# A change to a kernel

A Trainium2 kernel in raw Bass. Each change is traced through the code before it is run; then its result is given, and at the end why.

## The inputs

From the reference program:

~~~python
D_MODEL = 1024
BATCH = 1
SEQ = 512
DEPTH = 2
N_MIXERS = 2
GDN_HEADS = 8
GDN_DK = 128
GDN_DV = 128
GDN_CONV = 4
GDN_CHUNK = 64
GDN_IN = 2 * GDN_HEADS * GDN_DK + 2 * GDN_HEADS * GDN_DV + 2 * GDN_HEADS
DSA_HEADS = 16
DSA_QK_DIM = 64
DSA_V_DIM = 64
DSA_Q_LORA = 256
DSA_KV_LORA = 256
IDX_HEADS = 8
IDX_DIM = 64
TOPK_MAX = 256
Q_BLOCK = 128
DSA_IN = DSA_Q_LORA + DSA_KV_LORA + IDX_DIM + IDX_HEADS
FFN_HIDDEN = -(-8 * D_MODEL // (3 * 256)) * 256
NORM_EPS = 1e-6
L2_EPS = 1e-6
kernel_name = "hybrid_gdn_dsa_sandwich_adaln_trunk"
~~~

The reference program's inputs, by name, type and shape:

~~~text
x: float32 [1, 512, 1024]
c: float32 [1, 1024]
ada_w: float32 [2, 1024, 6144]
ada_b: float32 [2, 6144]
norm_g: float32 [2, 4, 1024]
ffn_w_in: float32 [2, 1024, 5632]
ffn_w_out: float32 [2, 2816, 1024]
gdn_w_in: float32 [1, 1024, 4112]
gdn_conv_w: float32 [1, 4, 3072]
gdn_a_log: float32 [1, 8]
gdn_dt_bias: float32 [1, 8]
gdn_norm_g: float32 [1, 128]
gdn_w_out: float32 [1, 1024, 1024]
dsa_w_in: float32 [1, 1024, 584]
dsa_q_norm_g: float32 [1, 256]
dsa_kv_norm_g: float32 [1, 256]
dsa_w_uq: float32 [1, 256, 1024]
dsa_w_uk: float32 [1, 16, 64, 256]
dsa_w_uv: float32 [1, 16, 256, 64]
dsa_w_qidx: float32 [1, 256, 512]
dsa_kidx_ln_g: float32 [1, 64]
dsa_kidx_ln_b: float32 [1, 64]
dsa_w_out: float32 [1, 1024, 1024]
~~~

## The kernel

This version passes the check below. Parts that the changes do not touch are left out, as marked.

~~~python
from contextlib import ExitStack
import concourse.bass as bass
from concourse import mybir
F32 = mybir.dt.float32
F32R = mybir.dt.float32r
ALU = mybir.AluOpType
ACT = mybir.ActivationFunctionType
AX_X = mybir.AxisListType.X
P = 128
BIG = 1.0e30
TAKEN = -3.0e38
EPS = 1e-6
class Chain:
    def __init__(self, eng, sem):
        self.eng, self.sem, self.n, self.turns = eng, sem, 0, None
# ... lines 16 to 43 left out
def over_heads(square, n=4):
    return square.unsqueeze(1).to_broadcast([P, n, square.shape[-1]])
def along(cols, m=P):
    return cols.unsqueeze(2).to_broadcast([P, cols.shape[-1], m])
def build_trunk(nc, x, c, ada_w, ada_b, norm_g, ffn_w_in, ffn_w_out,
# ... lines 49 to 51 left out
    _, S, D = x.shape
    DC = D // P
    NB = S // P
# ... lines 55 to 76 left out
    with ExitStack() as ctx:
# ... lines 78 to 100 left out
        ident = fixed("ident", [P, P])
        ones = fixed("ones", [P, P])
# ... lines 103 to 106 left out
        VEC = DC + 8 * DC + 1 + 2 * LC
        vec_t = fixed("vec_t", [P, VEC])
# ... lines 109 to 112 left out
        mod = fixed("mod", [P, 96])
        c_act = fixed("c_act", [P, DC])
        coef = fixed("coef", [P, 2, 4, DC])
# ... lines 116 to 119 left out
        x_t = fixed("x_t", [P, NB, D])
        eu = fixed("eu", [P, NB * H, P], at=x_at)
        small_at = place[0]
        diag = fixed("diag", [P, NB, P])
# ... lines 124 to 127 left out
        row_rinv = fixed("row_rinv", [P, 2, NB])
# ... lines 129 to 135 left out
        h_hi = fixed("h_hi", [P, DC, S], F32R)
        h_lo = fixed("h_lo", [P, DC, S], F32R)
# ... lines 138 to 147 left out
        h_raw = fixed("h_raw", [P, DC, S], at=h_base + 16384)
# ... lines 149 to 237 left out
        ps = ctx.enter_context(nc.psum_tensor("ps", [P, 8, S], F32))
        sems = {}
        def sem(name):
            if name not in sems:
                sems[name] = ctx.enter_context(nc.semaphore(name))
            return sems[name]
        raw_in = [sem(f"raw_in{i}") for i in range(2)]
        vec_in, x_in = sem("vec_in"), sem("x_in")
        hi_done, lo_done, tile_done = sem("hi_done"), sem("lo_done"), sem("tile_done")
        ada_here = [sem(f"ada_here{i}") for i in range(2)]
        ada_late = [sem(f"ada_late{i}") for i in range(2)]
        ada_used, ada_mm = sem("ada_used"), sem("ada_mm")
# ... lines 250 to 253 left out
        def f32(t):
            return t.bitcast(F32)
# ... lines 256 to 259 left out
        def shift(layer, k, d):
            at = layer * 48 + k * DC + d
            return mod[:, at:at + 1]
        SQ_BASE = [0, 2]
        def load_quad(sp, q, src_a, src_b, kc=8):
            for side, src in enumerate((src_a, src_b)):
                if not (isinstance(q, int) and q == 0):
                    sp.wait_ge(lo_done, q * 4 - 2 + 2 * side)
                if isinstance(src, list):
                    for dst, part, signal in src:
                        sp.dma_start(dst, part).then_inc(signal, 16)
                else:
                    sp.dma_start(raw[side][:, 0:kc, :], src).then_inc(raw_in[side], 16)
        def slab_here(j):
            if not isinstance(j, int) or j > 3:
                return ada_late
            return ada_here if j < 2 else [sem(f"slab_here{j}")] * 2
        def slab_place(j):
            return early_slab[j] if isinstance(j, int) and j in (2, 3) else ada_in
        def load_ada(sp, layer, jj):
            j = jj + 12 * layer
            src = ada_w[layer].rearrange("(b k p) n -> b p k n", b=2, p=P)
            for b in range(2):
                if not (isinstance(j, int) and j < 4 and j != 1):
                    if isinstance(j, int) and j == 1:
                        sp.wait_ge(ada_used, 1 + b)
                    else:
                        sp.wait_ge(ada_used, j * 2 - 1 + b)
                sp.dma_start(slab_place(j)[b][:, :, :], src[b][:, :, bass.ds(jj * 512, 512)])\
                    .then_inc(slab_here(j)[b], 16)
        def rows(w):
            return w.rearrange("(k p) n -> p k n", p=P)
        def act_split(act, q, s, kc=8, src=None, dst=None, free=None):
            act.wait_ge(raw_in[s // 2], q * 16 + 16)
            if free is not None:
                act.wait_ge(*free)
            elif not (isinstance(q, int) and q == 0):
                act.wait_ge(tile_done, q * 4 + s - 3)
            nc.scalar.activation(split_tile(w_hi, s, kc) if dst is None else dst(w_hi),
                                 raw_tile(s, kc) if src is None else src, ACT.Copy).then_inc(hi_done, 1)
        def split(eng, ops, q, s, kc=8, src=None, dst=None):
            eng.wait_ge(hi_done, q * 4 + s + 1)
            lo, hi = (split_tile(w, s, kc) if dst is None else dst(w) for w in (w_lo, w_hi))
            ops.tensor_tensor(lo, raw_tile(s, kc) if src is None else src, f32(hi),
                              ALU.subtract).then_inc(lo_done, 1)
        def dve_split(dve, q, s, kc=8, src=None, dst=None):
            split(dve, nc.vector, q, s, kc, src, dst)
        def pe_tile(pe, q, s, r_hi, r_lo, kc=8, before=None, ready=None, to=None):
            pe.wait_ge(lo_done, q * 4 + s + 1)
# ... lines 309 to 311 left out
            out_ = ps[:, s if to is None else to, :]
# ... lines 313 to 319 left out
        def pe_first_tokens(pe, q, m, tiles):
            part = slice(0, 2 * P)
            for s in tiles:
# ... lines 323 to 325 left out
                elif s >= 2:
# ... lines 327 to 329 left out
                for k in range(DC):
                    nc.tensor.matmul(ps[:, s, part], hi[:, k, :], h_hi[:, k, part], start=k == 0, stop=False,
                                     skip_group_check=True)
                    nc.tensor.matmul(ps[:, s, part], hi[:, k, :], h_lo[:, k, part], start=False, stop=False,
                                     skip_group_check=True)
        FIRST_TILES = [((0, 1, 2), (3,)), ((0, 1, 2, 3), ()), ((0, 1, 2), ())]
        def pe_last_tokens(pe, q, m, tiles):
            part, h = slice(2 * P, 4 * P), OUT_H[m]
            for s in tiles:
                pe.wait_ge(lo_done, q * 4 + s + 1)
                hi, lo = split_tile(w_hi, s), split_tile(w_lo, s)
                for k in range(DC):
                    if s == 0:
                        pe.wait_ge(sem("h_rounded"), 8 * h + 7 + (k >= 4))
                    nc.tensor.matmul(ps[:, s, part], hi[:, k, :], h_hi[:, k, part], start=False, stop=False,
                                     skip_group_check=True)
                    if k < DC - 1:
                        nc.tensor.matmul(ps[:, s, :], lo[:, k, :], h_hi[:, k, :], start=False, stop=False,
                                         skip_group_check=True)
            for s in tiles:
                hi, lo = split_tile(w_hi, s), split_tile(w_lo, s)
                for k in range(DC):
                    if s == 0:
                        pe.wait_ge(sem("h_made"), 8 * h + 7 + (k >= 4))
                    nc.tensor.matmul(ps[:, s, part], hi[:, k, :], h_lo[:, k, part], start=False, stop=False,
# ... lines 355 to 379 stand in the diff
                        ready(k)
                    last = product(s, k)
                last.then_inc(tile_done, 1)
                if after:
                    after(s)
        def ada_turn(j):
            return (0, 2, 1, 3)[j] if isinstance(j, int) and j < 4 else j
        def ada_sum(j):
            return tmp[:, 0, :] if isinstance(j, int) and j == 3 else ada_acc
        def dve_ada(dve, ch, j, quarter):
            b = quarter // 2
            if quarter % 2 == 0:
                if isinstance(j, int) and j < 4:
                    dve.wait_ge(slab_here(j)[b], (16, 32, 32, 32)[j])
                else:
                    dve.wait_ge(ada_late[b], j * 16 - 48)
            for k in (quarter % 2 * 2, quarter % 2 * 2 + 1):
                cc = c_act[:, 4 * b + k:4 * b + k + 1]
                if b == 0 and k == 0:
                    ins = nc.vector.tensor_scalar(ada_sum(j)[:, :], slab_place(j)[b][:, k, :], cc, None, ALU.mult)
# ... lines 400 to 406 stand in the diff
                    ch(ins)
        def dve_ada_beside(dve, ch, j, s, first=None, early=False):
            if s == 1 and not (isinstance(j, int) and j == first):
                dve_ada_out(dve, ch, j - 1)
            for quarter in (((), (0, 1, 2), (3,), ()) if early else ((), (0,), (1,), (2, 3)))[s]:
                dve_ada(dve, ch, j, quarter)
        def pe_ada(pe, j):
            pe.wait_ge(ada_used, ada_turn(j) * 2 + 2)
            at = 4 if isinstance(j, int) and j == 3 else 0
            if not isinstance(j, int) or j > 3:
                for n in range(4):
                    last = nc.tensor.transpose(ps[:, 7, n * P:(n + 1) * P], ada_acc[:, n * P:(n + 1) * P], ident[:, :])
# ... lines 419 to 427 stand in the diff
            if not isinstance(j, int) or j > 3:
                ch(nc.vector.tensor_reduce(ada_part[:, :], ps[:, 7, :].rearrange("p (n k) -> p n k", n=32), AX_X,
                                           ALU.add))
                ch(nc.vector.tensor_reduce(ada_rows[:, :], ada_part[:, :].rearrange("p (n k) -> p n k", n=4), AX_X,
                                           ALU.add))
                ch(nc.vector.tensor_tensor(mod[:, bass.ds(j * 4, 4)], ada_rows[:, :],
                                           bias_t[:, bass.ds(j * 4, 4)], ALU.add))
                return
            ch(nc.vector.tensor_tensor(mod[:, bass.ds(j * 4, 4)], ps[:, 7, at:at + 4],
                                       bias_t[:, bass.ds(j * 4, 4)], ALU.add))
        def dve_coef(dve, ch, layer, ks, d0=0, d1=DC):
            for k in ks:
                m = layer * 48 + (1, 2, 4, 5)[k] * DC
                g0 = DC + (layer * 4 + k) * DC
                ch(nc.vector.scalar_tensor_tensor(coef[:, layer, k, d0:d1], mod[:, m + d0:m + d1], 1.0,
                                                  vec_t[:, g0 + d0:g0 + d1], ALU.add, ALU.mult))
        def act_square(act, src, sq, d):
            nc.scalar.activation(sq[:, d, :], src[:, d, :], ACT.Square).then_inc(sem("sq_made"), 1)
        def pe_stat(pe, n, sq, d, chunks=DC):
            pe.wait_ge(sem("sq_made"), SQ_BASE[n] + d + 1)
            for b in range(NB):
                last = nc.tensor.matmul(ps[:, 4, b * P:(b + 1) * P], sq[:, d, b * P:(b + 1) * P], ones[:, :],
                                        start=d == 0 and b == 0, stop=d == chunks - 1,
                                        skip_group_check=True)
# ... lines 452 to 456 left out
        def dve_var(dve, n, width=D):
            dve.wait_ge(sem("stat_made"), n + 1)
            nc.vector.tensor_scalar(var[:, 0:NB], ps[:, 4, 0:NB * P:P], 1.0 / width, EPS,
                                    ALU.mult, ALU.add).then_inc(sem("row_made"), 1)
        def pool_root(pool, n):
            pool.wait_ge(sem("row_made"), 1 + 16 + n + 1)
            nc.gpsimd.tensor_tensor(rinv[:, NB * n:NB * n + NB], var[:, 0:NB], half[:, 0:NB], ALU.pow)\
                .then_inc(sem("row_root"), 1)
        def pe_bcast(pe, n):
            pe.wait_ge(sem("row_root"), 1 + 16 + n + 1)
            for b in range(NB):
                last = nc.tensor.transpose(ps[:, ROOT_BANK[n], b * P:(b + 1) * P],
                                           rinv[:, NB * n + b:NB * n + b + 1].to_broadcast([P, P]), ident[:, :])
            last.then_inc(sem("root_out"), 1)
        def act_first(act):
            act.wait_ge(x_in, 16)
# ... lines 473 to 522 stand in the diff
        OUT_H = [2, 3, 5]
        OUT_NORM = [(0, 2), (1, 0), (1, 2)]
        OUT_K = [DC, PARTS[2], DC, PARTS[2]]
        def load_out(sp, q, w, kc):
            w = rows(w)
            for q_at, k0 in ((q, 0), (q + 1, 4)):
                n = min(4, kc - k0) // 2
                if n == 1:
                    for side in range(2):
                        sp.wait_ge(lo_done, q_at * 4 - 2 + side)
                        sp.dma_start(flat(raw[0][:, :, :])[:, side * 1024:(side + 1) * 1024], w[:, k0 + side, :])\
                            .then_inc(raw_in[side], 16)
                    break
                dst = [flat(raw[side][:, :, :])[:, 0:n * 1024].rearrange("p (k n) -> p k n", n=1024)
                       for side in range(2)]
                load_quad(sp, q_at, [(dst[0], w[:, k0:k0 + n, :], raw_in[0])],
                          [(dst[1], w[:, k0 + n:k0 + 2 * n, :], raw_in[1])])
# ... lines 540 to 547 left out
        def out_split_act(act, m, q, s, free=None):
            src, dst = out_views(m, q, s)
            act_split(act, q, s, src=src, dst=dst, free=free)
        def out_split(eng, ops, m, q, s):
            src, dst = out_views(m, q, s)
            split(eng, ops, q, s, src=src, dst=dst)
        def out_hi_pool(pool, q, s):
            src, dst = out_views(2, q, s)
            pool.wait_ge(raw_in[s // 2], q * 16 + 16)
            pool.wait_ge(sem("relu_used"), 3 * IH)
            nc.gpsimd.tensor_copy(dst(w_hi), src).then_inc(hi_done, 1)
        def next_split_act(act, q, s):
            act_split(act, q, s, free=(tile_done, 4 * (q - 2) + s + 1))
# ... lines 561 to 567 stand in the diff
            last.then_inc(sem("h_mm"), 1)
        def act_cb(act, m, bank0):
            act.wait_ge(sem("h_mm"), DC + 1 if m == 0 else turn_no(m - 1, 3, 1) + 1)
            for j in range(2):
                nc.scalar.activation(CB[m][:, j * S:(j + 1) * S], ps[:, bank0 + j, :], ACT.Copy)\
                    .then_inc(sem("cb_out"), 1)
        def row(m, b, x):
            return 8 * m + 2 * b + x + (2 if m >= 2 else 0) if m < 3 else 26 + b
# ... lines 576 to 582 stand in the diff
        XS = [fixed(f"xs{m}", [P, D], at=conv_u_at if m == 0 else xs_at) for m in range(3)]
        NEXT_Q = (Q_FFN[0], Q_DSA, Q_FFN[1])
        Y_MM = [0, 20, 28, 48]
        def y_half(m, b, j):
            return ps[:, 2 * (b % 2) + j, :] if m % 2 == 0 else y_ffn[:, b, j * S:(j + 1) * S]
        def pe_turn_x(pe, m, b):
            if b >= 2:
                pe.wait_ge(sem("h_made"), 8 * OUT_H[m] + 2 * (b - 2) + 2)
            for g in range(2):
                pe.wait_ge(*((sem("x_diag"), diag_no(m, b)) if g == 0 else (sem("x_normed"), NB * m + b + 1)))
                for d in range(4):
                    last = nc.tensor.transpose(ps[:, 4 + 2 * (b % 2) + g, d * P:(d + 1) * P],
                                               XS[m][:, (4 * g + d) * P:(4 * g + d + 1) * P], ident[:, :])
                    if b == NB - 1 and g == 0 and d == 0:
                        last.then_inc(tile_done, 4)
                last.then_inc(sem("h_mm"), 1)
        def pe_out(pe, m, q, kc, s_hi, s_lo, ready=None, free=None):
            late = LATE[m]
            for b in range(NB):
                if b >= 2 and m % 2:
                    pe.wait_ge(sem("y_added"), 8 * (m // 2) + 2 * (b - 2) + 2)
                elif b >= 2:
                    pe.wait_ge(sem("row_sq"), sq_no(m, b - 2, 0) + 2)
                    pe.wait_ge(sem("y_scaled"), 8 * m + 2 * (b - 2) + 2)
                elif free:
# ... lines 608 to 614 left out
                for k in range(4):
                    if b == 0:
                        pe.wait_ge(lo_done, 4 * q + k + 1)
                        if ready:
                            ready(k)
# ... lines 620 to 625 left out
                for j in range(2):
                    for k in range(4, kc):
                        if b == 0:
                            per = 4 // (kc - 4)
                            pe.wait_ge(lo_done, 4 * q + 4 + (k - 4) * per + (per if per == 1 else j + 1))
                            if ready and j == 0:
                                ready(k)
                        if m == 0 and j == 0 and k == 4:
                            gdn_out_ready(pe, b, k)
                        last = product(k, j)
                    last.then_inc(sem("y_mm"), 1)
                if b and m < 3:
                    pe_turn_x(pe, m, b - 1)
            if m < 3:
                pe_first_tokens(pe, NEXT_Q[m], m, FIRST_TILES[m][0])
                pe_turn_x(pe, m, NB - 1)
# ... lines 642 to 648 stand in the diff
            def affine(dst, b, d):
                return nc.scalar.activation(dst[:, d, b * P:(b + 1) * P], ps[:, 4 + 2 * (b % 2), d * P:(d + 1) * P],
                                            ACT.Identity, scale=coef[:, layer, k, d:d + 1],
                                            bias=shift(layer, 3 * (k // 2), d))
            def high(b, g):
                toks, part = slice(b * P, (b + 1) * P), slice(4 * g, 4 * g + 4)
                nc.scalar.activation(h_hi[:, part, toks], h_raw[:, part, toks], ACT.Copy)\
                    .then_inc(sem("h_rounded"), 1)
            def h_first(b):
                act.wait_ge(sem("h_mm"), turn_no(m, b, 0))
                for d in range(4):
                    affine(h_raw, b, d).then_inc(sem("h_affine"), 1)
# ... lines 661 to 667 stand in the diff
                for d in range(4):
                    last = affine(h_hi, b, d)
                last.then_inc(sem("h_rounded"), 1)
                h_second(b)
            for b in range(NB):
                for j in range(2):
                    if m % 2:
                        act.wait_ge(sem("y_added"), 8 * (m // 2) + 2 * b + j + 1)
                    else:
                        act.wait_ge(sem("y_mm"), Y_MM[m] + 2 * b + j + 1)
                    act.wait_ge(sem("row_sq"), sq_no(m, b, 0) + j)
                    nc.scalar.activation(tmp[:, 2, :], y_half(m, b, j), ACT.Square, scale=D ** -0.5,
# ... lines 680 to 686 left out
                for j in range(2):
                    act.wait_ge(sem("x_made"), 2 * (NB * m + b) + j + 1)
                    act.wait_ge(sem("row_sq"), sq_no(m, b, 1) + j)
                    nc.scalar.activation(tmp[:, 2, :], x_t[:, b, j * S:(j + 1) * S], ACT.Square, scale=D ** -0.5,
# ... lines 691 to 693 left out
                act.wait_ge(sem("row_root"), row(m, b, 1) + 2)
                nc.scalar.activation(XS[m][:, S:D], x_t[:, b, S:D], ACT.Copy, scale=row_rinv[:, 1, b:b + 1])\
# ... lines 696 to 703 left out
        def dve_out(dve, m, nxt):
# ... lines 705 to 711 left out
            def scaled(b, meanwhile=None):
                if m % 2:
                    for j in range(2):
                        dve.wait_ge(sem("y_mm"), Y_MM[m] + 2 * b + j + 1)
                        nc.vector.tensor_tensor(y_half(m, b, j), y_half(m, b, j), ps[:, 2 * (b % 2) + j, :],
                                                ALU.add).then_inc(sem("y_added"), 1)
# ... lines 718 to 731 left out
                nc.vector.scalar_tensor_tensor(row_var[:, 0, b:b + 1], row_stat[:, 0, b, 0:1], EPS,
                                               row_stat[:, 0, b, 1:2], ALU.add, ALU.add).then_inc(sem("row_made"), 1)
                if meanwhile:
                    meanwhile()
                dve.wait_ge(sem("row_root"), row(m, b, 0) + 2)
                if m == 0 and b == 0:
                    dve.wait_ge(x_in, 32)
                for j in range(2):
                    dve.wait_ge(sem("y_scaled"), 8 * m + 2 * b + j + 1)
                    x_half = x_t[:, b, j * S:(j + 1) * S]
                    nc.vector.scalar_tensor_tensor(x_half, tmp[:, j, :], row_rinv[:, 0, b:b + 1], x_half,
                                                   ALU.mult, ALU.add).then_inc(sem("x_made"), 1)
            def root(b):
# ... lines 745 to 747 left out
                nc.vector.scalar_tensor_tensor(row_var[:, 1, b:b + 1], row_stat[:, 1, b, 0:1], EPS,
                                               row_stat[:, 1, b, 1:2], ALU.add, ALU.add).then_inc(sem("row_made"), 1)
                dve.wait_ge(sem("row_root"), row(m, b, 1) + 2)
                nc.vector.tensor_scalar(XS[m][:, 0:S], x_t[:, b, 0:S], row_rinv[:, 1, b:b + 1], None, ALU.mult)\
                    .then_inc(sem("x_diag"), 1)
            def h_scale(b, g):
                dve.wait_ge(sem("h_mm"), turn_no(m, b, g))
                for d in range(4):
                    nc.vector.tensor_scalar(h_raw[:, 4 * g + d, b * P:(b + 1) * P],
                                            ps[:, 4 + 2 * (b % 2) + g, d * P:(d + 1) * P],
                                            coef[:, layer, k, 4 * g + d:4 * g + d + 1],
                                            shift(layer, 3 * (k // 2), 4 * g + d),
                                            ALU.mult, ALU.add).then_inc(sem("h_scaled"), 1)
            def h_low(b, g):
# ... lines 762 to 768 stand in the diff
            for b in range(end):
                scaled(b)
                if m == 3:
                    continue
                if b:
                    h_scale(b - 1, 1)
                    h_low(b - 1, 0)
                    h_low(b - 1, 1)
# ... lines 777 to 785 left out
            dve.wait_ge(sem("h_rounded"), 8 * OUT_H[m] + 2 * end + 1)
# ... lines 787 to 793 left out
            h_here(dve, OUT_H[m], 7)
        def pool_out(pool, m):
            for b in range(NB):
                pool.wait_ge(sem("row_made"), row(m, b, 0) + 2)
                nc.gpsimd.tensor_tensor(row_rinv[:, 0, b:b + 1], row_var[:, 0, b:b + 1], half[:, 0:1], ALU.pow)\
                    .then_inc(sem("row_root"), 1)
# ... lines 800 to 802 left out
                nc.gpsimd.tensor_tensor(row_rinv[:, 1, b:b + 1], row_var[:, 1, b:b + 1], half[:, 0:1], ALU.pow)\
                    .then_inc(sem("row_root"), 1)
        def h_here(eng, m, d):
            eng.wait_ge(sem("h_made"), 8 * m + d + 1)
# ... lines 807 to 838 left out
        def act_in(act, n):
            act.wait_ge(tile_done, n + 1)
            bank = ps[:, gdn_bank(n), :]
            if TO_GATES <= n < TO_QUERIES:
                if n == TO_GATES:
                    act.wait_ge(ada_used, 20)
# ... lines 845 to 849 left out
        def dve_conv(dve, ch, n):
            dve.wait_ge(sem("gdn_out_of_ps"), n + 1)
            for j in range(CONV - 1):
                ins = nc.vector.scalar_tensor_tensor(conv_a[n % 2], conv_u[n % 2][:, j:j + S],
# ... lines 854 to 857 left out
                else:
                    ins.then_inc(sem("conv_made"), 1)
# ... lines 860 to 887 left out
        def act_gates_out(act):
            act.wait_ge(sem("small_mm"), 1)
            nc.scalar.activation(small_at_eu, ps[0:2 * H, 6, :], ACT.Copy).then_inc(sem("small_out"), 1)
# ... lines 891 to 903 left out
        def act_gates(act):
            act.wait_ge(sem("gate_abs"), 1)
            nc.scalar.activation(beta[:, :, :], ba[:, :, 0:H], ACT.Exp, scale=-1.0).then_inc(sem("gate_exp"), 1)
# ... lines 907 to 916 left out
        def dve_gates_made(dve, ch):
# ... lines 918 to 920 left out
            nc.vector.scalar_tensor_tensor(gate[:, :, :], g0, -1.0,
                                           dt_b[:, 1, :].unsqueeze(1).to_broadcast([P, NB, H]),
                                           ALU.mult, ALU.mult).then_inc(sem("small_made"), 1)
# ... lines 924 to 930 left out
        def dve_g_sums(dve, ch):
# ... lines 932 to 934 left out
            tt(gsum[:, 2, :, :], gsum[:, 1, :, :], gsum[:, 0, :, :], ALU.subtract).then_inc(sem("g_sums_made"), 1)
# ... lines 936 to 944 left out
        def act_abs(act, m):
# ... lines 946 to 948 left out
            for h in range(HG):
                nc.scalar.activation(unit(eu, m)[:, h, :], heads_of(2 + m % 2)[:, h, :], ACT.Abs, scale=-1.0,
                                     bias=column(gsum[:, 0, :, :], m, h)).then_inc(sem("abs_made"), 1)
        def act_decay(act):
            act.wait_ge(sem("g_sums_made"), 1)
            nc.scalar.activation(gexp[:, :, :, :], gsum[:, :, :, :], ACT.Exp).then_inc(sem("g_exp_made"), 1)
            for half_ in range(2):
                act.wait_ge(sem("abs_made"), HG * (4 * half_ + 4))
                part = eu[:, 16 * half_:16 * half_ + 16, :]
# ... lines 958 to 979 left out
        def act_eb(act, m):
            act.wait_ge(sem("nb_made"), 1)
            act.wait_ge(sem("e_made"), 1 + m // 4)
            for h in range(HG):
                last = nc.scalar.activation(unit(lt, m)[:, h, :], unit(eu, m)[:, h, :], ACT.Copy,
                                            scale=column(nb_f, m, h))
# ... lines 986 to 1013 left out
        def act_va(act, m):
            act.wait_ge(sem("nb_made"), 1)
            act.wait_ge(sem("v_turned"), m + 1)
            for h in range(HG):
                nc.scalar.activation(chunk(2 * H, m)[:, h, :], heads_of(2 + m % 2)[:, h, :], ACT.Copy,
                                     scale=column(a_f, m, h)).then_inc(sem("va_made"), 1)
# ... lines 1020 to 1244 left out
        def gdn_slot_pe(pe, n):
# ... lines 1246 to 1253 left out
            if n in (3, 6, 8, 11, 14, 16):
                pe_ada(pe, {3: 4, 6: 5, 8: 6, 11: 7, 14: 8, 16: 9}[n])
# ... lines 1256 to 1266 left out
            if n == 26:
                pe_quarter_z(pe)
            if n == 27:
                pe_half_w(pe)
            if n == 28:
                pe_half_z(pe)
            if n >= 26:
                pe_sum_of(pe, n - 18)
# ... lines 1275 to 1280 stand in the diff
            pe_first_quad(pe, 0, h_hi, h_lo, lambda k: h_here(pe, 0, k), after=lambda s: gdn_slot_pe(pe, s),
                          middle=lambda: late_shift(pe))
            for n in range(4, N_TILES):
                free = n - 3 if n < 6 else n - 1
                pe_tile(pe, n // 4, n % 4, h_hi, h_lo, before=lambda: pe.wait_ge(sem("gdn_out_of_ps"), free),
                        to=n % 2)
                gdn_slot_pe(pe, n)
            pe_sum_of(pe, 14)
            pe.wait_ge(sem("gdn_out_of_ps"), N_TILES - 1)
            k_turn(pe, 0)
# ... lines 1291 to 1309 left out
        def kg_out(act, m):
# ... lines 1311 to 1313 left out
            for h in range(HG):
                nc.scalar.activation(kg_ring[m % 2][:, h, :], heads_of(0)[:, h, :], ACT.Identity,
                                     scale=column(gexp[:, 2, :, :], m, h)).then_inc(sem("kg_made"), 1)
        def u_out(act, m):
            act.wait_ge(sem("u_mm"), m + 1)
            nc.scalar.activation(u_ring[m % 2], heads_of(5), ACT.Copy).then_inc(sem("u_made"), 1)
        def from_state(act, m):
            act.wait_ge(sem("f1_mm"), m - 1)
            for h in range(HG):
                nc.scalar.activation(chunk(0, m)[:, h, :], heads_of(3)[:, h, :], ACT.Identity,
                                     scale=column(gexp[:, 0, :, :], m, h)).then_inc(sem("t_made"), 1)
# ... lines 1325 to 1327 left out
        def o_rounded(act, m):
            act.wait_ge(sem("gated"), m + 1)
            nc.scalar.activation(unit_h(h_hi, m), unit_z(m), ACT.Copy).then_inc(sem("h_rounded"), 1)
# ... lines 1331 to 1346 left out
        def r_of(dve, m):
            dve.wait_ge(sem("ks_mm"), m - 1)
            for h in range(HG):
                nc.vector.scalar_tensor_tensor(r_ring[m % 2][:, h, :], heads_of(4)[:, h, :], column(nc_f, m, h),
                                               chunk(2 * H, m)[:, h, :], ALU.mult, ALU.add).then_inc(sem("r_made"), 1)
        def attn_of(dve, m):
            dve.wait_ge(sem("kq_mm"), m + 1)
            dve.wait_ge(sem("eu_made"), m + 1)
            tt(unit(eu, m), heads_of(2), unit(eu, m), ALU.mult).then_inc(sem("attn_made"), 1)
        def state_of(dve, m):
# ... lines 1357 to 1362 left out
            for h in range(HG):
                one = state[:, HG * g + h, :]
                nc.vector.scalar_tensor_tensor(one, one, column(gexp[:, 1, :, :], m, h), heads_of(6)[:, h, :],
                                               ALU.mult, ALU.add).then_inc(sem("s_made"), 1)
        def o_of(dve, m):
# ... lines 1368 to 1372 left out
            tt(chunk(0, m), heads_of(7), chunk(0, m), ALU.add).then_inc(sem("o_made"), 1)
# ... lines 1374 to 1408 left out
        def o_low(pool, m):
            pool.wait_ge(sem("h_rounded"), DC + m + 1)
            nc.gpsimd.tensor_tensor(unit_h(h_lo, m), unit_z(m), f32(unit_h(h_hi, m)), ALU.subtract)\
                .then_inc(sem("h_made"), 1)
        def o_normed(pool, m):
# ... lines 1414 to 1417 left out
            nc.gpsimd.tensor_tensor(chunk(0, m), chunk(0, m), along(rinv[:, at]), ALU.mult).then_inc(sem("on_made"), 1)
        def states_pool(pool):
# ... lines 1420 to 1426 left out
            pool.wait_ge(sem("h_made"), DC + UNITS)
# ... lines 1428 to 1440 left out
        def of_state(pe, m, first, bank, signal):
# ... lines 1442 to 1444 left out
            last.then_inc(sem(signal), 1)
# ... lines 1446 to 1509 left out
            pe.wait_ge(sem("h_made"), DC + 2 * b + 1 + (k >= 4))
# ... lines 1511 to 1532 left out
        def ffn_sp(sp, layer):
            w_in, w_out = rows(ffn_w_in[layer]), ffn_w_out[layer]
            for p in range(3):
# ... lines 1536 to 1541 left out
                part = w_out[F0[p] * P:(F0[p] + kc) * P, :]
# ... lines 1543 to 1545 left out
                part = rows(part)
                for j in range(2):
                    dst = [flat(raw[side][:, :, :]).rearrange("p (k n) -> p k n", n=S) for side in range(2)]
# ... lines 1549 to 1725 left out
        def dsa_split_act(act, quad, s):
            src, dst = dsa_views(quad, s)
# ... lines 1728 to 1732 left out
        def dsa_split_dve(dve, quad, s):
            src, dst = dsa_views(quad, s)
            dve_split(dve, Q_DSA + quad, s, src=src, dst=dst)
        def dsa_split_pool(pool, quad, s):
            src, dst = dsa_views(quad, s)
# ... lines 1738 to 1906 left out
        def latent_hi_act(act, half_):
            for k in range(LC):
                act.wait_ge(sem("lat_scaled"), half_ * LC + k + 1)
                dst = (cq_hi, ckv_hi)[half_]
# ... lines 1911 to 1920 left out
        def dsa_qkv_act(act):
# ... lines 1922 to 1932 left out
            for t in range(8):
                proj_ready(act, AT_UK + t)
                dst = (uk_hi, uk_lo)[t // 2 % 2]
# ... lines 1936 to 2021 left out
        def att_exps(act, u):
# ... lines 2023 to 2026 left out
            for a in range(2):
                act.wait_ge(sem("nmax_made"), 2 * u + a + 1)
                part = s_m[:, u % 2, a, 0:n]
                nc.scalar.activation(part, part, ACT.Exp, bias=nmax[:, 2 * (u % 2) + a:2 * (u % 2) + a + 1],
                                     scale=-1.0, accum_out=psum_p[:, i % 2, 2 * b + a:2 * b + a + 1])\
# ... lines 2032 to 2079 left out
        def att_act(act, nxt):
            for t in range(NU + 8):
# ... lines 2082 to 2091 left out
                if t >= 8 and t % NB == 0 and t // NB - 2 < AH // 2:
# ... lines 2093 to 2096 left out
                    nc.scalar.activation(rsum_t[0:40, :], ps[0:40, 6 + i % 2, 0:P], ACT.Copy).then_inc(sem("rt_out"), 1)
                if t >= 10 and t % NB == 2:
                    o_hi(act, t // NB - 2)
        def o_hi(act, i):
            act.wait_ge(sem("att_scaled"), i + 1)
            nc.scalar.activation(o_t_hi[:, i, :], o_sb[:, i % 2, :], ACT.Copy).then_inc(sem("h_rounded"), 1)
        def turned_out(eng, u, a):
# ... lines 2104 to 2107 left out
            if a == 0:
                ins = nc.scalar.activation(p_t[:, u % 2, a, 0:n], ps[:, 4 + a, 0:n], ACT.Copy)
            else:
                ins = nc.vector.tensor_copy(p_t[:, u % 2, a, 0:n], ps[:, 4 + a, 0:n])
            ins.then_inc(sem(f"pt_out{a}"), 1)
        def att_dve(dve, ch):
            def masked(u):
# ... lines 2115 to 2117 left out
                for a in range(2):
# ... lines 2119 to 2121 left out
                    nc.vector.tensor_tensor_reduce(s_m[:, u % 2, a, 0:n], ps[:, at, 0:n], mask[:, b, 0:n], -1.0, -TAKEN,
                                                   ALU.add, ALU.min, nmax[:, at:at + 1]).then_inc(sem("nmax_made"), 1)
# ... lines 2124 to 2146 left out
        def o_lo(dve, i):
            dve.wait_ge(sem("h_rounded"), 32 + i + 1)
            nc.vector.tensor_tensor(o_t_lo[:, i, :], o_sb[:, i % 2, :], f32(o_t_hi[:, i, :]), ALU.subtract)\
                .then_inc(sem("h_made"), 1)
# ... lines 2151 to 2153 left out
        def _(sp):
# ... lines 2155 to 2164 left out
            sp.dma_start(x_t[:, :, :], x[0].rearrange("(b p) d -> p b d", p=P)).then_inc(x_in, 16)
# ... lines 2166 to 2179 left out
            for dst, src in misc:
                sp.dma_start(dst, src).then_inc(sem("misc_in"), 16)
# ... lines 2182 to 2185 left out
            sp.dma_start(x_t[:, :, :], x[0].rearrange("(b p) d -> p b d", p=P)).then_inc(x_in, 16)
# ... lines 2187 to 2241 left out
        def _(act):
            act.wait_ge(sem("vec_out"), 1)
            nc.scalar.activation(c_act[:, :], vec_t[:, 0:DC], ACT.Silu).then_inc(sem("c_made"), 1)
            act_first(act)
            act.wait_ge(sem("misc_in"), 16 * N_MISC)
            nc.scalar.activation(ba_hi[:, :, :], ba_raw[:, :, :], ACT.Copy).then_inc(sem("ba_rounded"), 1)
# ... lines 2248 to 2258 left out
            act_out(act, 3, None)
        @block.vector
        def _(dve):
            ch = Chain(dve, sem("dve_chain"))
            dve.wait_ge(sem("vec_turned"), 1)
            nc.vector.tensor_copy(vec_t[:, :], ps[:, 6, 0:VEC]).then_inc(sem("vec_out"), 1)
            dve.wait_ge(sem("vec_out"), 1)
            ch.inc(nc.vector.tensor_copy(bias_t[:, :], ps[:, 6, 128:224]))
            ch(nc.vector.tensor_copy(conv_t[:, :, :], ps[:, 6, 256:352].rearrange("p (j k) -> p j k", j=CONV)))
# ... lines 2268 to 2292 stand in the diff
            for n in range(N_TILES):
                gdn_slot_dve(dve, ch, n)
            states_dve(dve, ch)
            dve_out(dve, 0, lambda s: dve_split(dve, Q_FFN[0], s))
            ffn_dve(dve, ch, 0)
            dve_out(dve, 1, lambda s: dve_split(dve, Q_DSA, s))
            dsa_in_dve(dve, ch)
            rounds = TOPK // 8
            score_dve(dve, 1)
# ... lines 2302 to 2310 left out
            dve.wait_ge(lo_done, 4 * Q_DSA + 12)
            att_dve(dve, ch)
            dve.wait_ge(lo_done, 4 * Q_DSA_OUT + 4)
# ... lines 2314 to 2316 left out
            dve_out(dve, 2, lambda s: dve_split(dve, Q_FFN[1], s))
# ... lines 2318 to 2320 left out
        def _(pe):
            pe.wait_ge(sem("consts"), 1)
            pe.wait_ge(vec_in, 16 * 7)
            for at, t, n in ((0, row_vec, VEC), (128, row_bias, 96), (256, row_conv, 96)):
                last = nc.tensor.transpose(ps[:, 6, at:at + n], t[:, :], ident[0:n, 0:n])
# ... lines 2326 to 2361 left out
~~~

## The check

Each version is built for the chip and then run in the instruction-level simulator with its race detector on. The run must end, and the outputs must be finite and agree with the reference within bounds. A version can fail by a data race, a semaphore race, a deadlock, NaN or inf, wrong values, a read of memory that it has not written, or a refusal by the build. The simulator fills memory that was never written with NaN and refuses most reads of bytes that still belong to an earlier tile.

## Change 1, to the kernel above

~~~diff
--- before.py
+++ after.py
@@ -355,25 +355,20 @@
                                      skip_group_check=True)
                 nc.tensor.matmul(ps[:, s, :], lo[:, DC - 1, :], h_hi[:, DC - 1, :], start=False, stop=True,
                                  skip_group_check=True).then_inc(tile_done, 1)
-        def pe_first_quad(pe, q, r_hi, r_lo, ready, before=None, after=None, between=None, middle=None):
+        def pe_first_quad(pe, q, r_hi, r_lo, ready, after=None, middle=None):
             side = 4
-            pe.wait_ge(lo_done, q * 4 + 4)
-            for s in range(4):
-                if before:
-                    before(s)
             def product(s, k):
                 hi, lo = split_tile(w_hi, s)[:, k, :], split_tile(w_lo, s)[:, k, :]
                 nc.tensor.matmul(ps[:, s, :], hi, r_hi[:, k, :], start=k == 0, stop=False)
                 nc.tensor.matmul(ps[:, s, :], hi, r_lo[:, k, :], start=False, stop=False)
                 return nc.tensor.matmul(ps[:, s, :], lo, r_hi[:, k, :], start=False, stop=k == DC - 1)
-            for k in range(side):
-                ready(k)
-                for s in range(4):
+            for s in range(4):
+                pe.wait_ge(lo_done, q * 4 + s + 1)
+                for k in range(side):
+                    if s == 0:
+                        ready(k)
                     product(s, k)
-                if between:
-                    between(k)
-            if middle:
-                middle()
+            middle()
             for s in range(4):
                 for k in range(side, DC):
                     if s == 0:
@@ -400,7 +395,10 @@
                 else:
                     ins = nc.vector.scalar_tensor_tensor(ada_sum(j)[:, :], slab_place(j)[b][:, k, :], cc,
                                                          ada_sum(j)[:, :], ALU.mult, ALU.add)
-                if k == 3:
+                if k == 3 and isinstance(j, int) and j == 3:
+                    ins.then_inc(ada_used, 2)
+                    dve.wait_ge(ada_used, 8)
+                elif k == 3:
                     ins.then_inc(ada_used, 1)
                     dve.wait_ge(ada_used, ada_turn(j) * 2 + b + 1)
                 else:
@@ -419,9 +417,16 @@
                 last.then_inc(ada_mm, 1)
                 return
             for n in range(4):
-                last = nc.tensor.matmul(ps[:, 7, at + n:at + n + 1], ada_sum(j)[:, n * P:(n + 1) * P], ones[:, 0:1],
-                                        start=True, stop=True)
+                out_ = ps[:, 7, at + n:at + n + 1]
+                last = nc.tensor.matmul(out_, ada_sum(j)[:, n * P:(n + 1) * P], ones[:, 0:1], start=j != 3, stop=True,
+                                        skip_group_check=True)
             last.then_inc(ada_mm, 1)
+        def pe_ada_direct(pe):
+            pe.wait_ge(slab_here(3)[1], 32)
+            for n in range(4):
+                for k in range(4):
+                    nc.tensor.matmul(ps[:, 7, 4 + n:5 + n], slab_place(3)[1][:, k, n * P:(n + 1) * P],
+                                     c_act[:, 4 + k:5 + k], start=n == 0 and k == 0, stop=False, skip_group_check=True)
         def dve_ada_out(dve, ch, j):
             dve.wait_ge(ada_mm, ada_turn(j) + 1)
             at = 4 if isinstance(j, int) and j == 3 else 0
@@ -473,50 +478,64 @@
             for b in range(NB):
                 nc.scalar.activation(junk[:, b, :], x_t[:, b, :], ACT.Square, scale=D ** -0.5,
                                      accum_out=row_stat[:, 0, b, 0:1]).then_inc(sem("row_sq"), 1)
-            for d in range(DC):
-                act.wait_ge(sem("h_mm"), d + 1)
-                nc.scalar.activation(h_raw[:, d, :], ps[:, d % 4, :], ACT.Copy).then_inc(sem("h_affine"), 1)
-                if d % 2:
-                    act_split(act, 0, d // 2)
-            for d in range(DC):
-                act.wait_ge(sem("h_scaled"), d + 1)
-                nc.scalar.activation(h_hi[:, d, :], h_raw[:, d, :], ACT.Copy).then_inc(sem("h_rounded"), 1)
+            act.wait_ge(sem("row_root"), 1)
+            for b in (2, 3):
+                nc.scalar.activation(x_t[:, b, :], x_t[:, b, :], ACT.Copy, scale=row_rinv[:, 0, b:b + 1])\
+                    .then_inc(sem("x_scaled"), 1)
+            act.wait_ge(sem("h_mm"), 1)
+            nc.scalar.activation(h_raw[:, DC - 1, :], ps[:, 4, :], ACT.Copy).then_inc(sem("last_turned"), 1)
+            act_split(act, 0, 0)
+            act.wait_ge(sem("coef_made"), 1)
+            for d in range(4):
+                act_first_h(act, d)
+                if d == 1:
+                    act_split(act, 0, 1)
+            act_split(act, 0, 2)
+            act_split(act, 0, 3)
+            act.wait_ge(sem("shift_out"), 1)
+            act.wait_ge(sem("coef_made"), 2)
+            for d in range(4, DC):
+                act_first_h(act, d)
+        def act_first_h(act, d):
+            if d < DC - 1:
+                act.wait_ge(sem("h_mm"), d + 2)
+            else:
+                act.wait_ge(sem("last_turned"), 1)
+            src = h_raw[:, d, :] if d == DC - 1 else ps[:, d, :]
+            for dst, signal in ((h_hi, "h_rounded"), (h_raw, "h_affine")):
+                nc.scalar.activation(dst[:, d, :], src, ACT.Identity, scale=coef[:, 0, 0, d:d + 1],
+                                     bias=shift(0, 0, d)).then_inc(sem(signal), 1)
         def dve_first_root(dve):
             dve.wait_ge(sem("row_sq"), NB)
             nc.vector.tensor_scalar(row_var[:, 0, :], row_stat[:, 0, :, 0], EPS, None, ALU.add)\
                 .then_inc(sem("row_made"), 1)
             dve.wait_ge(sem("row_root"), 1)
-            nc.vector.tensor_tensor(diag[:, :, :], over_heads(ident[:, :]), along(row_rinv[:, 0, :]),
-                                    ALU.mult).then_inc(sem("x_diag"), 1)
+            for b in range(2):
+                nc.vector.tensor_scalar(x_t[:, b, :], x_t[:, b, :], row_rinv[:, 0, b:b + 1], None, ALU.mult)\
+                    .then_inc(sem("x_scaled"), 1)
         def pool_first_root(pool):
             pool.wait_ge(sem("row_made"), 1)
             nc.gpsimd.tensor_tensor(row_rinv[:, 0, :], row_var[:, 0, :], half[:, 0:NB], ALU.pow)\
                 .then_inc(sem("row_root"), 1)
         def pe_first_turn(pe):
-            pe.wait_ge(sem("x_diag"), 1)
-            for d in range(DC):
-                if d == 6:
+            pe.wait_ge(sem("x_scaled"), NB)
+            for d in (DC - 1, 0, 1, 2, 3, 4, 5, 6):
+                if d == 4:
                     pe_ada(pe, 2)
-                if d >= 4:
-                    pe.wait_ge(sem("h_affine"), d - 3)
+                    pe.wait_ge(sem("last_turned"), 1)
                 for b in range(NB):
-                    last = nc.tensor.matmul(ps[:, d % 4, b * P:(b + 1) * P], x_t[:, b, d * P:(d + 1) * P],
-                                            diag[:, b, :], start=True, stop=True)
+                    last = nc.tensor.transpose(ps[:, 4 if d == DC - 1 else d, b * P:(b + 1) * P],
+                                               x_t[:, b, d * P:(d + 1) * P], ident[:, :])
                 last.then_inc(sem("h_mm"), 1)
-        def dve_first_h(dve, d0):
-            def low(d):
-                dve.wait_ge(sem("h_rounded"), d + 1)
-                nc.vector.tensor_tensor(h_lo[:, d, :], h_raw[:, d, :], f32(h_hi[:, d, :]), ALU.subtract)\
-                    .then_inc(sem("h_made"), 1)
-            for d in range(d0, d0 + 4):
-                dve.wait_ge(sem("h_affine"), d + 1)
-                nc.vector.tensor_scalar(h_raw[:, d, :], h_raw[:, d, :], coef[:, 0, 0, d:d + 1],
-                                        shift(0, 0, d), ALU.mult, ALU.add).then_inc(sem("h_scaled"), 1)
-                if d > d0:
-                    low(d - 1)
-            low(d0 + 3)
-            if d0:
-                h_here(dve, 0, DC - 1)
+        def dve_first_coef(dve, d0):
+            nc.vector.scalar_tensor_tensor(coef[:, 0, 0, d0:d0 + 4], mod[:, DC + d0:DC + d0 + 4], 1.0,
+                                           vec_t[:, DC + d0:DC + d0 + 4], ALU.add, ALU.mult)\
+                .then_inc(sem("coef_made"), 1)
+        def dve_first_low(dve, d):
+            dve.wait_ge(sem("h_rounded"), d + 1)
+            dve.wait_ge(sem("h_affine"), d + 1)
+            nc.vector.tensor_tensor(h_lo[:, d, :], h_raw[:, d, :], f32(h_hi[:, d, :]), ALU.subtract)\
+                .then_inc(sem("h_made"), 1)
         def raw_half(s):
             return flat(raw[s // 2][:, :, :])[:, (s % 2) * 1024:(s % 2 + 1) * 1024]
         OUT_Q = [Q_GDN_OUT, Q_FFN[0] + N_FFN - 2, Q_DSA_OUT, Q_FFN[1] + N_FFN - 2]
@@ -561,7 +580,7 @@
         def dve_gate(dve, m):
             nc.vector.tensor_copy(gates[:, m, :], coef[:, m // 2, 1 + 2 * (m % 2), :]).then_inc(sem("x_diag"), 1)
         def pe_cb(pe, m, bank0):
-            pe.wait_ge(sem("x_diag"), 2 if m == 0 else diag_no(m - 1, NB - 1) + 1 if m == 1 else diag_no(m - 1, -1))
+            pe.wait_ge(sem("x_diag"), 1 if m == 0 else diag_no(m - 1, NB - 1) + 1 if m == 1 else diag_no(m - 1, -1))
             for d in range(DC):
                 last = nc.tensor.transpose(ps[:, bank0 + d // 4, d % 4 * P:(d % 4 + 1) * P],
                                            gates[:, m, d:d + 1].to_broadcast([P, P]), ident[:, :])
@@ -576,7 +595,7 @@
         def sq_no(m, b, x):
             return NB + 2 * (8 * m + 2 * b + x if m < 3 else 24 + b)
         def diag_no(m, b):
-            return 3 + 6 * m + b - (1 if m >= 2 else 0)
+            return 2 + 6 * m + b - (1 if m >= 2 else 0)
         def turn_no(m, b, g):
             return DC + 1 + 9 * m + 2 * b + g + 1
         xs_at = cb_at - 4096
@@ -642,7 +661,7 @@
                 pe_first_tokens(pe, NEXT_Q[m], m, FIRST_TILES[m][1])
             if 1 <= m < 3:
                 pe.wait_ge(sem("h_affine"), DC + 12 * m + 12)
-                pe.wait_ge(sem("h_scaled"), DC + 20 * m + 12)
+                pe.wait_ge(sem("h_scaled"), 20 * m + 12)
                 pe_cb(pe, m + 1, 4)
         def act_out(act, m, nxt):
             layer, k = OUT_NORM[m] if m < 3 else (0, 0)
@@ -661,7 +680,7 @@
                 act.wait_ge(sem("h_affine"), DC + 12 * m + 4 * b + 4)
                 high(b, 0)
             def h_second(b):
-                act.wait_ge(sem("h_scaled"), DC + 20 * m + 4 * b + 4)
+                act.wait_ge(sem("h_scaled"), 20 * m + 4 * b + 4)
                 high(b, 1)
             def h_last(b):
                 act.wait_ge(sem("h_mm"), turn_no(m, b, 0))
@@ -762,7 +781,7 @@
                 toks, part = slice(b * P, (b + 1) * P), slice(4 * g, 4 * g + 4)
                 dve.wait_ge(sem("h_rounded"), 8 * OUT_H[m] + 2 * b + g + 1)
                 if b == NB - 1:
-                    dve.wait_ge(sem("h_scaled"), DC + 20 * m + 12 + (8 if g == 0 else 4))
+                    dve.wait_ge(sem("h_scaled"), 20 * m + 12 + (8 if g == 0 else 4))
                 nc.vector.tensor_tensor(h_lo[:, part, toks], h_raw[:, part, toks], f32(h_hi[:, part, toks]),
                                         ALU.subtract).then_inc(sem("h_made"), 1)
             end = NB - 1
@@ -1275,6 +1294,7 @@
             if n == 30:
                 pe_cb(pe, 0, 6)
         def late_shift(pe):
+            pe_ada_direct(pe)
             pe_ada(pe, 1)
             pe_ada(pe, 3)
         def gdn_in_pe(pe):
@@ -2268,25 +2288,30 @@
             dve.wait_ge(sem("c_made"), 1)
             for part in range(4):
                 dve_ada(dve, ch, 0, part)
+            for part in range(2):
+                dve_ada(dve, ch, 2, part)
             dve_first_root(dve)
             dve_ada_out(dve, ch, 0)
-            for part in range(4):
+            for part in range(2, 4):
                 dve_ada(dve, ch, 2, part)
-            for s in range(4):
+            dve_ada_out(dve, ch, 2)
+            dve_first_coef(dve, 0)
+            dve_split(dve, 0, 0)
+            for d in range(4):
+                dve_first_low(dve, d)
+            for s in range(1, 4):
                 dve_split(dve, 0, s)
-            dve_ada_out(dve, ch, 2)
-            dve_coef(dve, ch, 0, [0], 0, 4)
-            dve_first_h(dve, 0)
             for part in range(4):
                 dve_ada(dve, ch, 1, part)
-            for part in range(4):
+            for part in range(2):
                 dve_ada(dve, ch, 3, part)
             dve.wait_ge(ada_mm, 4)
             nc.vector.tensor_tensor(mod[:, 4:8], ps[:, 7, 0:4], bias_t[:, 4:8], ALU.add).then_inc(sem("shift_out"), 1)
             dve_ada_out(dve, ch, 3)
-            dve_coef(dve, ch, 0, [0], 4, 8)
-            dve.wait_ge(sem("shift_out"), 1)
-            dve_first_h(dve, 4)
+            dve_first_coef(dve, 4)
+            for d in range(4, DC):
+                dve_first_low(dve, d)
+            h_here(dve, 0, DC - 1)
             dve.wait_ge(sem("ba_rounded"), 1)
             nc.vector.tensor_tensor(ba_lo[:, :, :], ba_raw[:, :, :], f32(ba_hi[:, :, :]), ALU.subtract)\
                 .then_inc(sem("ba_split"), 1)
~~~

### Trace

1. The hunks, in order.
   - `pe_first_quad`: one `lo_done` wait per tile, loops swapped to s outer and k inner, banks 0-3.
   - `dve_ada`: slab 3's k==3 step raises `ada_used` by 2.
   - `pe_ada`: `start=j != 3`. A new `pe_ada_direct` writes bank 7, columns 4..7.
   - `act_first`, `dve_first_root`, `pe_first_turn`: x_t is scaled in place and transposed into banks 4, 0..3, 4, 5, 6. New semaphores are `x_scaled`, `last_turned` and `coef_made`.
   - `dve_first_coef`/`dve_first_low` replace `dve_first_h`.
   - `pe_cb`, `diag_no`: `x_diag` counts drop by 1. Four `h_scaled` thresholds drop by DC.
   - `late_shift` calls `pe_ada_direct` first. The vector block is reordered, and slab 3 runs parts 0 and 1 only.

2. `pe_first_quad`. Does product(s=0, k=0) overwrite bank 0 while ScalarE still reads it? `ready(0)` waits for `h_made` 1. That increment comes from `dve_first_low(0)`, which waits for `h_rounded` 1 and `h_affine` 1, the two ScalarE reads of `ps[:, 0, :]`. By the end of s=0, `h_made` has reached 4, so banks 0..3 are all read before s=1 starts bank 1. In the second half `ready(4..7)` runs at s==0. The order holds.

3. Weight splits. Tile 0 waits for `lo_done` 1 and tile 3 for 4. ScalarE issues split 0 before `act_first_h(0)`, split 1 after d=1, and splits 2 and 3 after d=3. VectorE does split 0, lows 0..3, then splits 1..3. Low 2 needs ScalarE's d=2, which sits behind `act_split(act, 0, 1)`. That split needs only `raw_in[0]`, because q=0 carries no `tile_done` wait. There is no cycle here.

4. `ada_used`. The order of slabs is 0, 2, 1, 3. Slab 0 gives 1, 2; slab 2 gives 3, 4; slab 1 gives 5, 6. For slab 3, quarters 0 and 1 cover b=0, k=0..3, and the last adds 2, giving 8. The following wait is `ada_used` 8, and `pe_ada(3)` waits for 3*2+2 = 8. `load_ada` for j=4 waits for 7 and then 8, both reachable, and `ada_in` was last used by slab 1 at 6. The counts agree.

5. First turn. PE waits for `x_scaled` 4: two from VectorE, two from ScalarE. `d=7` goes to bank 4 and raises `h_mm` to 1. ScalarE copies it to `h_raw[:, 7, :]` and raises `last_turned`. PE waits for that before reusing bank 4 for d=4. `pe_ada(2)` waits for `ada_used` 4, which VectorE reaches after its own first root and `dve_ada_out(0)`; neither needs anything later from PE than slab 0's product. `act_first_h(d)` waits for `h_mm` d+2, which matches the order 7, 0, 1, ... For d=7 both writes take `src` as `h_raw[:, 7, :]`; the `h_hi` write comes first and the `h_raw` one is in place on the same elements. It closes.

6. Coefficients. `dve_first_coef(0)` reads `mod[:, 8:12]`, slab 2's output, after `dve_ada_out(2)`. `shift(0, 0, d)` for d<4 is slab 0's `mod[:, 0:4]`. For d>=4 ScalarE waits for `shift_out` 1 and `coef_made` 2. The writers are ordered before the readers.

7. Renumbering. The old `x_diag` had one increment before `dve_gate(0)`; it is gone, so `pe_cb` at 1 and `diag_no(0, 0)` = 2 are consistent. The old `dve_first_h` raised `h_scaled` eight times; these are gone and the printed thresholds drop by 8. `h_affine` still receives 8 and `h_mm` still receives 8. Thresholds in left-out lines cannot be checked.

8. `pe_ada_direct`, operands. The stationary operand is `slab_place(3)[1][:, k, 128 columns]`, the moving one is `c_act[:, 4+k:5+k]`, and the output is [128, 1] fp32. Waiting for 32 on `slab_here(3)[1]` is right, since both halves share one semaphore. `c_act` is ordered through `h_made`, which VectorE raises after `c_made`. VectorE's read of bank 7 in `dve_ada_out(2)` also precedes `h_made` 1, so the writes do not meet it. Whether another tile later reuses the early slab bytes behind `ada_used` alone stands in left-out lines.

9. Do the sums for slab 3 survive in bank 7? VectorE now sums only b=0 (512 of the 1024 contraction rows) into `tmp[:, 0, :]`. The b=1 half must come from `pe_ada_direct`. Its first product, n=0 k=0, has `start=True`: bits of bank 7 are cleared on all four quadrants and column 4 is written. Products n=0, k=1..3 add. For n=1, k=0 the bit of column 5 is clear, so it overwrites and k=1..3 add. At the end columns 4..7 hold the b=1 sums, bits set.

10. Next in `late_shift` comes `pe_ada(pe, 1)`: at=0 and `start=j != 3` is True on each of its four products, at columns 0, 1, 2, 3 of the same bank. The Trainium skill on PSUM says a `first_mm` matmul clears the written bits over the entire 2 KiB bank in the quadrants it writes, not only at its own columns. M is 128, so all quadrants are hit. The data in columns 4..7 stay, but their bits become clear.

11. Then `pe_ada(pe, 3)` issues, with `start=False` at columns 4..7. Each bit is clear, so each product overwrites instead of adding. Matmuls run in program order on TensorE, so this occurs on every schedule. The b=1 sum is lost. `skip_group_check=True` on the direct and slab-3 products turns off the group check there. `pe_stat`, with `start=d == 0 and b == 0` over four column blocks, depends on the same bank-wide clear.

12. Consequence. `dve_ada_out(3)` writes `mod[:, 12:16]` from columns 4..7 plus bias, with half of the contraction missing. `dve_first_coef(4)` turns it into `coef[:, 0, 0, 4:8]`, the modulation scale of chunks 4..7 of layer 0's first norm. Half the model channels enter the first mixer with a wrong but finite scale. The `mod[:, 4:8]` write reads columns 0..3, which are correct.

13. Weighing. The printed waits give no deadlock and no unordered access. The one certain fault is the bank-wide clear between the direct products and `pe_ada(3)`. It raises no error and makes nothing non-finite; it shows in the comparison with the reference. A race on the early slab is only possible, in unprinted lines. The forecast is finite wrong values.

Verdict before the run: it gives wrong values (chance of passing: 5 in 100).

### Result

The version failed with a data race.

~~~text
RaceCondition: Single-core race (core 0)
WRITE(ada_acc_74) without proper synchronization with prior op READ(ada_acc_74) which is PE instruction #4, but this WRITE is only synchronized with PE instructions through #3.
Prior Instruction I-5735 :  PE Matmult wait:S[ada_used]>=2 out=[dt.float32@ps_set+3584:[[4096, 128], [1, 1]]] in=[dt.float32@ones_50_set:[[128, 128], [1, 1]], dt.float32@ada_acc_74_set:[[512, 128], [1, 128]]] start_tensor_calc=True stop_tensor_calc=True tile_size=(128, 128) tile_position=(0, 0) 
Current Instruction I-2889 : DVE TensorScalarPtr wait:S[slab_here2]>=32 out=[dt.float32@ada_acc_74_set:[[512, 128], [1, 512]]] in=[dt.float32@early_slab20_85_set:[[2048, 128], [1, 512]], dt.float32@c_act_59_set:[[8, 128], [1, 1]]] op0=AluOpType.mult reverse0=False op1=AluOpType.bypass reverse1=False apply_transpose=False is_tensor_scalar_addr=False is_scalar_tensor_tensor=False is_tensor_tensor_scan=False negate_second_output=False  update:S[dve_chain]++1
  Fil
~~~

## Why change 1 failed

Another version passed the same check. Against the failing version:

~~~diff
--- before.py
+++ after.py
@@ -1295,8 +1295,8 @@
                 pe_cb(pe, 0, 6)
         def late_shift(pe):
             pe_ada_direct(pe)
+            pe_ada(pe, 3)
             pe_ada(pe, 1)
-            pe_ada(pe, 3)
         def gdn_in_pe(pe):
             pe_first_quad(pe, 0, h_hi, h_lo, lambda k: h_here(pe, 0, k), after=lambda s: gdn_slot_pe(pe, s),
                           middle=lambda: late_shift(pe))
@@ -2288,10 +2288,10 @@
             dve.wait_ge(sem("c_made"), 1)
             for part in range(4):
                 dve_ada(dve, ch, 0, part)
+            dve_ada_out(dve, ch, 0)
             for part in range(2):
                 dve_ada(dve, ch, 2, part)
             dve_first_root(dve)
-            dve_ada_out(dve, ch, 0)
             for part in range(2, 4):
                 dve_ada(dve, ch, 2, part)
             dve_ada_out(dve, ch, 2)
~~~

The race is on the shared accumulator. `ada_sum(j)` returns `ada_acc` for every slab but 3, so slabs 0 and 2 use the same bytes. Slab 0's last quarter raises `ada_used` to 2. That releases `pe_ada(pe, 0)`, whose matmuls read `ada_acc`; I-5735 writes offset 3584 = 7 × 512, which is bank 7, column 0.

The changed vector block then runs `dve_ada(dve, ch, 2, part)` for parts 0 and 1 before `dve_ada_out(dve, ch, 0)`. Slab 2's first `tensor_scalar`, I-2889, waits only for `slab_here2` to reach 32, which a DMA signals, and overwrites `ada_acc`. VectorE's wait on `ada_used` 2 sees its own increments and says nothing of PE. The wait on `ada_mm` 1 stands in `dve_ada_out(0)`, now too late. The rule is in the message: the write is synchronized with PE through #3, and the read is #4.

Hunk 2 of the repair puts `dve_ada_out(0)` ahead of slab 2. This is a real cure, since `ada_mm` is incremented by the last reading matmul. A chip is exposed too: the Trainium skill's overview says engines run in parallel and unsynchronized access to one memory is a real hazard. Slab 0's sums could mix with slab 2's. That damage was not run.

The trace in hindsight. Step 4 listed "The order of slabs is 0, 2, 1, 3" and closed on "The counts agree". It checked the slab inputs and the semaphore totals, but never asked who still reads `ada_acc` when the next slab overwrites it. The step 1 line "The vector block is reordered" was not followed either. The removed order had all four parts of slab 2 after `dve_ada_out(dve, ch, 0)`; that call's `dve.wait_ge(ada_mm, ada_turn(j) + 1)`, with value 1, protected the buffer. `return tmp[:, 0, :] if isinstance(j, int) and j == 3 else ada_acc` shows the sharing. Step 13's "no unordered access" was therefore false, and so were its "one certain fault" and its forecast of finite wrong values: the check stopped at the race. Step 1 also miscounted: the diff lowers three `h_scaled` thresholds by DC, in `pe_out`, `h_second` and `h_low`, not four; this has no part in the failure.

Steps 9 to 12 named a second fault: `pe_ada(1)` clears bank 7's written bits before slab 3's `start=False` products. By the PSUM page it holds for the failing version, though its result was not run. The passing version does not have it: hunk 1 puts `pe_ada(pe, 3)` directly after `pe_ada_direct(pe)`.

To carry over. When a change starts the next partial sum earlier, check for each reused accumulator that the writer still waits for the other engine's completion of the previous read; a wait on the writer's own increments does not give that order.
